# A change to a kernel

A Trainium2 kernel in raw Bass for eight cores. Each change is traced through the code before it is run; then its result is given, and at the end why.

## The inputs

From the reference program:

~~~python
D_MODEL = 1024
BATCH = 8
SEQ = 2048
DEPTH = 2
PLE_DIM = 256
HEAD_DIM = 64
DA_HEADS = 4
DA_V = 2 * HEAD_DIM
DA_QK = DA_HEADS * 2 * HEAD_DIM
DA_WIDTH = DA_HEADS * DA_V
MLA_HEADS = 8
MLA_NOPE = 64
MLA_ROPE = 32
MLA_V = 64
MLA_Q_RANK = 256
MLA_KV_RANK = 128
MLA_WIDTH = MLA_HEADS * MLA_V
SW_HEADS = 8
SW_KV_HEADS = 2
SW_GROUP = SW_HEADS // SW_KV_HEADS
SW_WINDOW = 128
SW_WIDTH = SW_HEADS * HEAD_DIM
N_BRANCHES = 3
REL_BUCKETS = 32
REL_MAX_DIST = 128
BIAS_HEADS = DA_HEADS + SW_HEADS
Q_BLOCK = 128
ROPE_THETA = 10000.0
EPS = 1e-6
NEG = -1e30
IN_SIZES = (DA_QK, DA_QK, DA_WIDTH, DA_WIDTH,
            MLA_Q_RANK, MLA_KV_RANK, MLA_ROPE, MLA_WIDTH,
            SW_HEADS * HEAD_DIM, SW_KV_HEADS * HEAD_DIM, SW_KV_HEADS * HEAD_DIM, SW_WIDTH,
            N_BRANCHES * D_MODEL)
IN_TOTAL = sum(IN_SIZES)
def setup_inputs(seed: int = 0) -> dict:
    key = jax.random.key(seed)
    ks = jax.random.split(key, 24)
    f32 = jnp.float32
    def nrm(k, shape, scale):
        return jax.random.normal(k, shape, f32) * scale
    def gain(k, shape):
        return 1.0 + 0.05 * jax.random.normal(k, shape, f32)
    start = jax.random.randint(ks[2], (BATCH, 1), 0, 4096, dtype=jnp.int32)
    positions = start + jnp.arange(SEQ, dtype=jnp.int32)[None, :]
    return {
        "x": nrm(ks[0], (BATCH, SEQ, D_MODEL), 1.0),
        "p": nrm(ks[1], (DEPTH, BATCH, SEQ, PLE_DIM), 1.0),
        "positions": positions,
        "rel_bias": nrm(ks[3], (REL_BUCKETS, BIAS_HEADS), 0.3),
        "norm_pre": gain(ks[4], (DEPTH, D_MODEL)),
        "norm_post": gain(ks[5], (DEPTH, D_MODEL)),
        "w_in": nrm(ks[6], (DEPTH, D_MODEL, IN_TOTAL), D_MODEL ** -0.5),
        "da_lambda": nrm(ks[7], (DEPTH, 4, HEAD_DIM), 0.1),
        "da_subln": gain(ks[8], (DEPTH, DA_V)),
        "mla_q_norm": gain(ks[9], (DEPTH, MLA_Q_RANK)),
        "mla_w_qb": nrm(ks[10], (DEPTH, MLA_Q_RANK, MLA_HEADS * (MLA_NOPE + MLA_ROPE)), MLA_Q_RANK ** -0.5),
        "mla_kv_norm": gain(ks[11], (DEPTH, MLA_KV_RANK)),
        "mla_w_kvb": nrm(ks[12], (DEPTH, MLA_KV_RANK, MLA_HEADS * (MLA_NOPE + MLA_V)), MLA_KV_RANK ** -0.5),
        "sw_sinks": nrm(ks[13], (DEPTH, SW_HEADS), 0.5),
        "w_br_a": nrm(ks[14], (DEPTH, DA_WIDTH, D_MODEL), DA_WIDTH ** -0.5),
        "w_br_b": nrm(ks[15], (DEPTH, MLA_WIDTH, D_MODEL), MLA_WIDTH ** -0.5),
        "w_br_c": nrm(ks[16], (DEPTH, SW_WIDTH, D_MODEL), SW_WIDTH ** -0.5),
        "w_out": nrm(ks[17], (DEPTH, D_MODEL, D_MODEL), D_MODEL ** -0.5),
        "w_ple_gate": nrm(ks[18], (DEPTH, D_MODEL, D_MODEL), D_MODEL ** -0.5),
        "w_ple_proj": nrm(ks[19], (DEPTH, PLE_DIM, D_MODEL), PLE_DIM ** -0.5),
    }
~~~

## The kernel

This version passes the check below. Parts that the changes do not touch are left out, as marked.

~~~python
import math
import numpy as np
import ml_dtypes
import concourse.bass as bass
import concourse.mybir as mybir
from concourse.ap import AP
from concourse.bass_utils import run_bass_kernel_spmd
F32 = mybir.dt.float32
BF16 = mybir.dt.bfloat16
I32 = mybir.dt.int32
U8 = mybir.dt.uint8
AF = mybir.ActivationFunctionType
ALU = mybir.AluOpType
AX = mybir.AxisListType
S_ = 2048
D_ = 1024
NT = 16
NL = 2
# ... lines 19 to 21 left out
OFF = dict(a_q=0, a_k=512, a_v=1024, a_z=1536, b_lat=2048, b_z=2464,
           c_q=2976, c_k=3488, c_v=3616, c_z=3744, g=4256)
SCB = 96.0 ** -0.5
class Sem:
# ... lines 26 to 31 left out
    def mark(self, *key, by=1):
        self.n += by
        self.table[key] = self.n
        return by
# ... lines 36 to 45 stand in the diff
        + [("c", hd, s) for hd in C_HEADS for s in range(4)])
NJ = len(JOBS)
NA = 64
NB = 128
def pieces(job):
    st, hd, s = job
    if st == "c":
# ... lines 53 to 82 stand in the diff
    heads = []
    for st, hd, s in JOBS:
        if (st, hd) not in heads:
            heads.append((st, hd))
    for hk in heads:
# ... lines 88 to 97 left out
        for n, p, w in slots:
# ... lines 99 to 121 stand in the diff
    nc = bass.Bass("TRN2", target_bir_lowering=False)
    def DI(name, shape, dt):
        return nc.dram_tensor(name, list(shape), dt, kind="ExternalInput")
# ... lines 125 to 147 left out
    out_d = nc.dram_tensor("out", [S_, D_], F32, kind="ExternalOutput")
    scr_d = nc.dram_tensor("scr", [12, 383], F32, kind="Internal")
    bc_d = nc.dram_tensor("bc_scr", [128, 2 * 8 * 256], BF16, kind="Internal")
    xs_d = nc.dram_tensor("x_scr", [S_, D_], F32, kind="Internal")
    u_d = nc.dram_tensor("u_scr", [12, 128, S_], BF16, kind="Internal")
    ARENA = 212736
    arena = nc.alloc_sbuf_tensor("arena", [128, ARENA], U8)
    top = [0]
# ... lines 156 to 169 left out
    def f32(*shape): return alloc(shape, F32, 4)
    def b16(*shape): return alloc(shape, BF16, 2)
    def i32(*shape): return alloc(shape, I32, 4)
    def vf32(off, *shape): return view(off, shape, F32, 4)
    def vb16(off, *shape): return view(off, shape, BF16, 2)
    ps_t = nc.alloc_psum_tensor("ps", [128, 8, 512], F32)
    def PS(b, n=512): return ps_t[:, b, 0:n]
# ... lines 177 to 180 left out
    def sem(name):
        s = Sem(nc, name, seen)
        sems.append(s)
        return s
# ... lines 185 to 194 left out
    s_nw = sem("newton_step")
# ... lines 196 to 201 left out
    s_wz = sem("dma_weights_z")
    s_wl = sem("dma_weights_latent")
    s_wu = sem("dma_weights_latent_up")
    s_S = sem("scores")
    s_T = sem("scores_in_sbuf")
    s_P = sem("probs")
    s_W = sem("probs_merged")
# ... lines 209 to 215 stand in the diff
    s_pw = sem("pool_step")
# ... lines 217 to 219 left out
    s_kvT = sem("dma_kv_latent_transposed")
# ... lines 221 to 234 stand in the diff
    s_uz = sem("krope_tokens")
# ... lines 236 to 264 left out
    maskB = b16(128)
    maskZ = b16(128)
    stat = f32(64)
# ... lines 268 to 273 stand in the diff
    rsA = f32(16)
# ... lines 275 to 293 left out
    bC0 = b16(2, 8, 256)
# ... lines 295 to 307 stand in the diff
    krm = [vf32(o_tr + 1024 * i, NT, 16) for i in range(4)]
    lamb = vf32(o_tr, 256)
    fT = vf32(o_tr + 1024, 128)
    o_stg = top[0]
# ... lines 312 to 331 stand in the diff
    o_l = top[0]
    q_tm = b16(NT, 128)
    latqT = b16(2, S_)
# ... lines 335 to 344 stand in the diff
    y2 = b16(8, S_)
    m_y = top[0]
    WG = [b16(8, 3, 128), b16(8, 3, 128)]
    WB = [b16(4, 3, 128), b16(4, 3, 128)]
# ... lines 349 to 354 left out
    top[0] = m_y
# ... lines 356 to 362 left out
    hn = [b16(D_), b16(D_)]
    yj = [b16(D_), b16(D_), b16(D_)]
    V2 = [PSP(0), PSP(2)]
# ... lines 366 to 400 stand in the diff
            out += AFTER[(n - 1, len(pieces(JOBS[n - 1])) - 1)]
        if n < NJ:
# ... lines 403 to 408 left out
    TPOS = {u: i for i, u in enumerate(TMPU)}
    PAIR = {}
    np_ = 0
# ... lines 412 to 423 stand in the diff
        for s in dma:
# ... lines 425 to 431 left out
        for hd in range(12):
# ... lines 433 to 494 left out
    def pe_attention(pe, l):
        pair_free = {}
        o_free = {}
        piece_no = [0]
        def project(u):
# ... lines 500 to 504 left out
            ring = ring_key(u)
# ... lines 506 to 512 stand in the diff
                    mm = pe.matmul(PS(b), w[:, kc, :], hT[:, kc, tb * 512:(tb + 1) * 512], start=kc == 0, stop=kc == 7)
            elif kind == "av":
                t = u[1]
                if t == 0:
# ... lines 517 to 525 stand in the diff
                        mm = pe.matmul(PS(b)[:, t2 * 256:(t2 + 1) * 256], hT[:, kc, t * 128:(t + 1) * 128], Wz[:, kc, :],
                                       start=kc == 0, stop=kc == 7)
            elif kind == "lat":
# ... lines 529 to 566 left out
        def scores(n, p):
# ... lines 568 to 595 left out
            for half in range((w + 511) // 512):
# ... lines 597 to 601 left out
                if near < b:
# ... lines 603 to 606 left out
                    else:
                        mm = pe.matmul(ps[:, near - a:b - a], ident, maskB[:, near - i * 128:b - i * 128],
                                       start=False, stop=True, skip_group_check=True)
            mm.then_inc(s_S.h, s_S.mark(l, n, p))
# ... lines 611 to 669 stand in the diff
            np_ = len(pieces(JOBS[n])) if n < NJ else 1
            for p in range(np_):
                if n < NJ:
# ... lines 673 to 692 left out
    def act_attention(act, l):
        def finish(u):
# ... lines 695 to 705 left out
            elif kind == "ck":
                ins = act.activation(out=kr[0][:, u[1] * 512:(u[1] + 1) * 512], in_=PS(b), func=AF.Copy)
            elif kind == "av":
# ... lines 709 to 715 stand in the diff
                if t > 0:
                    act.wait_ge(s_st.h, s_st.at(l, t - 1))
                act.activation(out=sqj[:, 0:256], in_=PS(b)[:, 0:256], func=AF.Square, accum_out=sql[:, t:t + 1])
# ... lines 719 to 729 left out
            elif kind == "bq":
                if u == ("bq", 0, 0):
                    act.wait_ge(s_uz.h, s_uz.at(l))
                ins = act.activation(out=ta[:, 0:384], in_=PS(b)[:, 0:384], func=AF.Copy)
            elif kind == "bk":
                if u[1] == 0 and u[2] == 0:
# ... lines 736 to 763 stand in the diff
            if st == "a":
                for m in range(2):
                    act.wait_ge(s_T.h, s_T.at(l, n, last - 1 + m))
                    buf = SB[s_slots(n)[m]]
                    dcol = d0[:, hd % 2, s:s + 1] if m == 0 else d1[:, n % 4:n % 4 + 1]
                    ins = act.activation(out=buf[:, 0:N], in_=buf[:, 0:N], func=AF.Exp, scale=-1.0,
                                         bias=mn[:, 4 * (n % 4) + 2 * m + (last // 2):4 * (n % 4) + 2 * m + (last // 2) + 1], accum_out=dcol)
# ... lines 771 to 780 stand in the diff
            bank = 4 + gi % 2
            half = (s // 8) % 2
            act.wait_ge(s_V.h, s_V.at(l, n))
# ... lines 784 to 876 left out
    def dve_attention(dve, l):
        def minima(n):
# ... lines 879 to 887 left out
            for p, (m, c0, w) in enumerate(pieces(JOBS[n])):
                dve.wait_ge(s_S.h, s_S.at(l, n, p))
                if c0 == 0:
                    if st == "a" and n >= 2 and m == 0:
                        dve.wait_ge(s_W.h, s_W.at(l, n - 2))
                    if st == "b":
# ... lines 894 to 900 stand in the diff
                    start = mn[:, k:k + 1]
# ... lines 902 to 906 left out
        def merge(n):
# ... lines 908 to 913 left out
            if n >= 4:
                dve.wait_ge(s_W.h, s_W.at(l, n - 4))
            dve.reciprocal(out=rc, in_=d1[:, n % 4:n % 4 + 1]).then_inc(s_nw.h, s_nw.mark())
            dve.wait_ge(s_nw.h, s_nw.n)
# ... lines 918 to 927 stand in the diff
            half = s // 8
            dve.wait_ge(s_O.h, s_O.at(l, n // 4))
            dve.wait_ge(s_nw.h, s_nw.n)
# ... lines 931 to 933 left out
            dve.scalar_tensor_tensor(out=nc_[:, 0:8], in0=dd, scalar=EPS, in1=dd, op0=ALU.mult, op1=ALU.mult).then_inc(s_nw.h, s_nw.mark())
            dve.wait_ge(s_nw.h, s_nw.n)
# ... lines 936 to 954 stand in the diff
        dve.scalar_tensor_tensor(out=fT[:, 64:128], in0=lamb[:, 128:192], scalar=1.0, in1=lamb[:, 192:256], op0=ALU.mult, op1=ALU.mult,
                                 accum_out=stat[:, 37:38]).then_inc(s_lm.h, s_lm.mark(l, "dots"))
# ... lines 957 to 963 left out
        for n in range(NSLOT):
# ... lines 965 to 968 left out
            for j in DUE.get(n - 2, []):
# ... lines 970 to 980 stand in the diff
                dve.tensor_scalar(out=nv[:, 16:32], in0=sql[:, 16:32], scalar1=1.0 / 128.0, scalar2=EPS, op0=ALU.mult, op1=ALU.add
                                  ).then_inc(s_nw.h, s_nw.mark())
# ... lines 983 to 1007 left out
        dve.tensor_scalar(out=w1, in0=ang, scalar1=1.0 / (2.0 * math.pi), scalar2=MAGIC, op0=ALU.mult, op1=ALU.add).then_inc(s_setv.h, s_setv.mark("r0"))
# ... lines 1009 to 1034 left out
        for hd in range(12):
# ... lines 1036 to 1110 left out
    def pool_attention(pool, l):
        def w_in(dst, c0, ncols):
            return pool.dma_start(out=dst, in_=AP(win_d, l * D_ * IN_TOTAL + c0, [[IN_TOTAL, 128], [128 * IN_TOTAL, 8], [1, ncols]]))
        def own():
# ... lines 1115 to 1123 stand in the diff
            e = RING[r]
            slot = r % NRING
            w = WR[slot]
            s = s_wr[slot]
            if r >= NRING:
                pool.wait_ge(s_pj.h, s_pj.at(l, RING[r - NRING] + (3,)))
            if e[0] == "cq":
# ... lines 1131 to 1141 stand in the diff
            if kind in ("az", "bz", "cz"):
                pool.tensor_tensor(out=tb_, in0=tb_, in1=ta, op=ALU.mult).then_inc(s_pw.h, s_pw.mark())
                pool.wait_ge(s_pw.h, s_pw.n)
                if kind == "az":
# ... lines 1146 to 1148 left out
                    pool.tensor_tensor(out=szg[u[1]][:, 2 * u[2]:2 * u[2] + 2, :].rearrange("p t (h c) -> p (t h) c", c=128),
# ... lines 1150 to 1159 stand in the diff
                    pool.wait_ge(s_row.h, s_row.at(l, "rows"))
# ... lines 1161 to 1171 left out
            elif kind == "bq":
# ... lines 1173 to 1192 left out
                pool.tensor_tensor(out=q4[:, :, 64:80], in0=r[0], in1=r[1], op=ALU.subtract)
                pool.tensor_tensor(out=q4[:, :, 80:96], in0=r[2], in1=r[3], op=ALU.add).then_inc(s_post.h, s_post.mark(l, u))
# ... lines 1195 to 1206 stand in the diff
            pool.wait_ge(s_post.h, s_post.n)
# ... lines 1208 to 1215 left out
        def a_u(n):
# ... lines 1217 to 1226 left out
            if half == 0 and hd > 0:
                pool.wait_ge(s_uT.h, s_uT.at(l, hd - 1))
            for e in range(2):
                t0 = (8 if e == 0 else 0) + 4 * half
# ... lines 1231 to 1260 stand in the diff
        pool.dma_start(out=wkvb, in_=AP(wkvb_d, l * 128 * 1024, [[1024, 128], [1, 1024]])).then_inc(s_wu.h, s_wu.mark(l, by=16))
        for u in FIRST:
            post(u)
        for n in range(NSLOT):
            if n <= NJ:
                for u in units_before(n):
                    post(u)
# ... lines 1268 to 1291 stand in the diff
            pool_attention(pool, l)
# ... lines 1293 to 1332 left out
    def sp_attention(sp, l):
        def row(out, in_):
# ... lines 1335 to 1356 stand in the diff
                sp.wait_ge(s_post.h, s_post.at(l, u))
# ... lines 1358 to 1372 left out
        for n in range(NSLOT):
# ... lines 1374 to 1380 left out
            for j in DUE.get(n - 4, []):
                st, hd, s = JOBS[j]
                if st == "a" and s == 15:
# ... lines 1384 to 1386 left out
                    sp.dma_start_transpose(out=stg[0].rearrange("p (a b) -> p a b", b=128), in_=u_tm.rearrange("p a b -> p (a b)")
                                           ).then_inc(s_uT.h, s_uT.mark(l, hd, by=16))
            for j in DUE.get(n - 5, []):
                st, hd, s = JOBS[j]
# ... lines 1391 to 1403 stand in the diff
# ... lines 1404 to 1421 left out
        sp.dma_start(out=gpre0, in_=bcast_row(npre_d, 0, D_)).then_inc(s_row.h, s_row.mark("gpre0", by=16))
# ... lines 1423 to 1426 left out
        sp.dma_start(out=scr_d.ap(), in_=tvec[0:12, :]).then_inc(s_scr.h, s_scr.mark("t", by=16))
        sp.wait_ge(s_scr.h, s_scr.at("t"))
        sp.dma_start(out=Thk, in_=AP(scr_d, 0, [[1, 128], [383, 12], [1, 256]])).then_inc(s_scr.h, s_scr.mark("thk", by=16))
# ... lines 1430 to 1433 left out
        sp.dma_start(out=bc_d.ap(), in_=bC0.rearrange("p a b c -> p (a b c)")).then_inc(s_bcd.h, s_bcd.mark(by=16))
# ... lines 1435 to 1508 left out
    half = 16
# ... lines 1510 to 1539 left out
~~~

## The check

Each version is built for the chip and then run in the instruction-level simulator with its race detector on. The run must end, and the outputs must be finite and agree with the reference within bounds. A version can fail by a data race, a semaphore race, a deadlock, NaN or inf, wrong values, a read of memory that it has not written, or a refusal by the build. The simulator fills memory that was never written with NaN and refuses most reads of bytes that still belong to an earlier tile.

## Change 1, to the kernel above

~~~diff
--- before.py
+++ after.py
@@ -36,10 +36,7 @@
     def at(self, *key):
         return self.seen.get(key, 1)
 def tile_of(st, s):
-    if st == "a":
-        return 8 + s // 2 if s % 2 == 0 else s // 2
-    g = 4 + (s // 2) // 2 if (s // 2) % 2 == 0 else (s // 2) // 2
-    return 2 * g + s % 2
+    return 8 + s // 2 if s % 2 == 0 else s // 2
 C_HEADS = [0, 4, 1, 5, 2, 6, 3, 7]
 JOBS = ([("a", hd, s) for hd in range(4) for s in range(16)]
         + [("b", hd, s) for hd in range(8) for s in range(16)]
@@ -53,30 +50,26 @@
         return [(0, 0, 1024)]
     n = (tile_of(st, s) + 1) * 128
     return [(m, c0, min(1024, n - c0)) for c0 in range(0, n, 1024) for m in range(2 if st == "a" else 1)]
+def four(*k):
+    return [k + (i,) for i in range(4)]
+def eight(*k):
+    return [k + (i,) for i in range(8)]
 UNITS = {
-    ("a", 0): [("av", t) for t in range(16)] + [("az", 0, i) for i in range(8)] + [("aq", 1, i) for i in range(4)]
-    + [("ak", 1, i) for i in range(4)],
-    ("a", 1): [("aq", 2, i) for i in range(4)] + [("ak", 2, i) for i in range(4)] + [("az", 1, i) for i in range(8)],
-    ("a", 2): [("lat", t) for t in range(16)] + [("aq", 3, i) for i in range(4)] + [("ak", 3, i) for i in range(4)]
-    + [("kv", i) for i in range(4)],
-    ("a", 3): [("bq", 0, i) for i in range(4)] + [("bk", 0, i) for i in range(4)] + [("bv", 0, i) for i in range(4)],
+    ("a", 0): [("av", t) for t in range(16)] + eight("az", 0) + four("aq", 1) + four("ak", 1),
+    ("a", 1): four("aq", 2) + four("ak", 2) + eight("az", 1),
+    ("a", 2): [("lat", t) for t in range(16)] + four("aq", 3) + four("ak", 3) + four("kv"),
+    ("a", 3): four("bq", 0) + four("bk", 0) + four("bv", 0) + eight("bz", 0),
+    ("b", 0): four("bq", 1) + four("bk", 1),
+    ("b", 1): four("bq", 2) + four("bk", 2) + four("bv", 1) + eight("bz", 1)[:4],
+    ("b", 2): four("bq", 3) + four("bk", 3) + eight("bz", 1)[4:],
+    ("b", 3): four("bq", 4) + four("bk", 4) + four("bv", 2),
+    ("b", 4): four("bq", 5) + four("bk", 5),
+    ("b", 5): four("bq", 6) + four("bk", 6) + four("bv", 3) + eight("cz", 0)[:4],
+    ("b", 6): four("bq", 7) + four("bk", 7) + eight("cz", 0)[4:],
+    ("b", 7): eight("cz", 1) + four("cv") + four("ck") + four("cq", 0),
+    ("c", 0): four("cq", 1), ("c", 4): [], ("c", 1): four("cq", 2), ("c", 5): [],
+    ("c", 2): four("cq", 3), ("c", 6): [], ("c", 3): [], ("c", 7): [],
 }
-for h_ in range(8):
-    UNITS[("b", h_)] = [("bz", h_ // 2, i) for i in range(4)] if h_ % 2 == 0 else []
-    if h_ < 7:
-        UNITS[("b", h_)] += [("bq", h_ + 1, i) for i in range(4)] + [("bk", h_ + 1, i) for i in range(4)]
-        if h_ % 2 == 1:
-            UNITS[("b", h_)] += [("bv", (h_ + 1) // 2, i) for i in range(4)]
-UNITS[("b", 7)] += ([("cv", i) for i in range(4)] + [("ck", i) for i in range(4)] + [("cq", 0, i) for i in range(4)]
-                    + [("cz", 0, i) for i in range(4)])
-UNITS[("c", 0)] = [("cq", 1, i) for i in range(4)]
-UNITS[("c", 4)] = [("cz", 2, i) for i in range(4)]
-UNITS[("c", 1)] = [("cq", 2, i) for i in range(4)]
-UNITS[("c", 5)] = []
-UNITS[("c", 2)] = [("cz", 1, i) for i in range(4)]
-UNITS[("c", 6)] = [("cq", 3, i) for i in range(4)] + [("cz", 3, i) for i in range(4)]
-UNITS[("c", 3)] = []
-UNITS[("c", 7)] = []
 FIRST = [("aq", 0, i) for i in range(4)] + [("ak", 0, i) for i in range(4)]
 def spread():
     after = {}
@@ -99,23 +92,19 @@
             run += w
             due = min(len(units), int(math.ceil(len(units) * run / total)))
             if hk == ("a", 0):
-                due = max(due, (4, 8, 12, 14, 16)[min(n, 4)])
+                due = max(due, (3, 6, 8, 10)[min(n, 3)])
             if (n, p) == slots[-1][:2]:
                 due = len(units)
             after[(n, p)] = units[done:due]
             done = due
     return after
 AFTER = spread()
-LAG = {"a": 3, "b": 2, "c": 2}
-DUE = {}
-for n_, (st_, hd_, s_) in enumerate(JOBS):
-    if st_ == "b" and s_ % 2 == 0:
-        continue
-    DUE.setdefault(n_ + LAG[st_], []).append(n_)
-NSLOT = NJ + 6
-RING = ([(nm, hd) for hd in range(4) for nm in ("aq", "ak")] + [("bz", p) for p in range(3)]
-        + [("bz", 3), ("cv",), ("ck",), ("cq", 0), ("cz", 0), ("cq", 1), ("cz", 2), ("cq", 2), ("cz", 1), ("cq", 3), ("cz", 3)])
+LAG = 4
+DUE = {n_ + LAG: [n_] for n_ in range(NJ)}
+NSLOT = NJ + LAG + 4
+RING = [(nm, hd) for hd in range(4) for nm in ("aq", "ak")] + [("cv",), ("ck",)] + [("cq", g) for g in range(4)]
 NRING = 3
+ZSEQ = [(nm, half) for nm in ("az", "bz", "cz") for half in range(2)]
 def ring_key(u):
     return u[:-1] if u[:-1] in RING else None
 def emit(seen):
@@ -209,7 +198,7 @@
     s_PT = [sem("dma_probs_transposed_%d" % i) for i in range(4)]
     s_V = sem("pv_done")
     s_O = sem("o_copied")
-    s_Od = sem("o_scaled")
+    s_Od = sem("u_bc")
     s_pj = sem("projected")
     s_ev = sem("projection_copied")
     s_post = sem("projection_finished")
@@ -221,14 +210,13 @@
     s_krT = sem("dma_krope_transposed")
     s_kr1 = sem("krope_second_copy")
     s_qT = [sem("dma_q_transposed_%d" % i) for i in range(2)]
-    s_on = sem("ones_set")
     s_cvp = sem("window_v_ready")
     s_bcl = sem("dma_window_bias_back")
     s_sk = sem("sink_in_bias")
     s_ra = sem("row_scale_a")
     s_ua = sem("u_a")
     s_uT = sem("dma_u_transposed")
-    s_u = sem("u_bc")
+    s_uB = [sem("dma_u_bc_transposed_%d" % i) for i in range(2)]
     s_ud = [sem("dma_u_out_%d" % i) for i in range(2)]
     s_lm = sem("lambda_step")
     s_le = sem("lambda_exp")
@@ -268,6 +256,8 @@
     mn = f32(16)
     mn4 = f32(2, 4)
     d0 = f32(2, 16)
+    dB = f32(32)
+    rdB = f32(4)
     d1 = f32(4)
     cc = f32(8)
     sqA = f32(16)
@@ -295,13 +285,20 @@
     gpre0 = f32(D_); hn0 = [b16(D_), b16(D_)]; junk0 = b16(D_)
     top[0] = M0
     SB = [f32(2048), f32(2048), f32(1024), f32(1024)]
+    o_v = top[0]
+    b16(12288)
+    v_all = [vb16(o_v, NT, 256), vb16(o_v + 8192, NT, 256)]
+    Wv = vb16(o_v + 16384, 8, 512)
+    Ocp = [vf32(o_v + 16384, 8, 128), vf32(o_v + 20480, 8, 128)]
+    vB = [vb16(o_v + 4096 * p, NT, 128) for p in range(4)]
+    UB = [vb16(o_v + 16384 + 4096 * p, NT, 128) for p in range(2)]
+    o_y = top[0]
     PB = [b16(2048), b16(2048), b16(1024), b16(1024)]
-    o_pt = top[0]
-    b16(6144)
-    PTA = [vb16(o_pt, 16, 128), vb16(o_pt + 8192, 8, 128), vb16(o_pt + 4096, 16, 128), vb16(o_pt + 10240, 8, 128)]
-    PTB = [vb16(o_pt, 16, 256), vb16(o_pt + 8192, 8, 256)]
+    PT = [b16(16, 128), b16(16, 128), b16(8, 128), b16(8, 128)]
     qr = [b16(S_), b16(S_)]
+    o_kr = top[0]
     kr = [b16(S_), b16(S_)]
+    o_wr = top[0]
     WR = [b16(8, 128) for _ in range(NRING)]
     o_tr = top[0]
     TR = [[f32(512), f32(512)], [f32(512), f32(512)]]
@@ -312,20 +309,11 @@
     b16(4096)
     stg = [vb16(o_stg, S_), vb16(o_stg + 4096, S_)]
     u_tm = vb16(o_stg + 4096, NT, 128)
-    o_v = top[0]
-    b16(12288)
-    v_all = [vb16(o_v, NT, 256), vb16(o_v + 8192, NT, 256)]
-    Wv = vb16(o_v + 16384, 8, 512)
-    Ocp = [vf32(o_v + 16384, 8, 128), vf32(o_v + 20480, 8, 128)]
-    vB = [vb16(o_v + 6144 * p, NT, 192) for p in range(4)]
+    o_wz = top[0]
+    Wz = b16(8, 256)
     o_sz = top[0]
-    b16(8192)
-    szg = [vb16(o_sz, NT, 256), vb16(o_sz + 8192, NT, 256)]
-    rd = [vf32(o_sz + 8192, 512), vf32(o_sz + 10240, 512)]
-    tt = [vf32(o_sz + 12288, 512), vf32(o_sz + 14336, 512)]
-    szB = [vb16(o_sz, S_), vb16(o_sz + 4096, S_)]
+    szg = [b16(NT, 256), b16(NT, 256)]
     o_g = top[0]
-    Wz = b16(8, 256)
     Wlat = b16(8, 416)
     krraw = f32(NT, 32)
     bC = vb16(o_g, 2, 8, 256)
@@ -335,10 +323,9 @@
     kvT = b16(S_)
     wqb = b16(2, 768)
     wkvb = b16(1024)
-    cv = vb16(o_l, NT, 320)
-    cvp = vb16(o_l + 10240, NT, 320)
-    cvall = vb16(o_l, 2 * NT * 320)
-    assert top[0] - o_l >= 20480
+    cv = vb16(o_l, NT, 128)
+    cvp = vb16(o_l + 4096, NT, 128)
+    szC1 = vb16(o_l + 8192, NT, 256)
     hnq = [b16(256), b16(256)]
     top[0] = M0
     uT = b16(12, S_)
@@ -366,35 +353,26 @@
     G2 = PSP(4)
     P2 = PSP(6)
     def lam_init(l): return 0.8 - 0.6 * math.exp(-0.3 * l)
+    def slot4(n):
+        return (0, 2, 1, 3)[n % 4]
     def s_slots(n):
-        st, hd, s = JOBS[n]
-        if st == "a":
+        if JOBS[n][0] == "a":
             return (0, 1) if n % 2 == 0 else (2, 3)
-        return ((n - NA) % 4,) if st == "b" else ()
-    def p_slot(n):
-        st = JOBS[n][0]
-        return (0, 2, 1, 3)[n % 4] if st == "a" else n % 4 if st == "b" else 2 + n % 2
-    def pt_user(n):
-        st = JOBS[n][0]
-        if st == "a":
-            return ("a", n % 4)
-        if st == "b":
-            return ("b", ((n - NA) // 2) % 2)
-        return ("c", n % 2)
-    def pt_prev(n):
-        st = JOBS[n][0]
-        if st == "a":
-            return n - 4 if n >= 4 else None
-        if st == "b":
-            q = (n - NA) // 2
-            return (62, 63)[q] if q < 2 else NA + 2 * (q - 2) + 1
-        return NA + NB - 1 if n - NA - NB < 2 else n - 2
-    def p_prev(n):
-        if JOBS[n][0] == "c":
-            return NA + NB - 2 + n % 2 if n - NA - NB < 2 else n - 2
-        if NA <= n < NA + 4:
-            return (60, 62, 61, 63)[n - NA]
-        return n - 4 if n >= 4 else None
+        return (slot4(n),)
+    def wait_turned(h, l, n):
+        if n >= 4:
+            h.wait_ge(s_PT[n % 4].h, s_PT[n % 4].at(l, n - 4))
+    def gate_of(st, hd):
+        return (szC1 if st == "c" and hd >= 4 else szg[hd // 4]), (hd % 4) * 64
+    def side_of(st, hd):
+        return (hd // 2) % 2 if st == "b" else hd // 4
+    def chunk_of(st, hd):
+        return {"a": hd, "b": 4 + hd // 2, "c": 8 + hd // 2}[st]
+    def d_col(n):
+        return (n - NA) % 32 if JOBS[n][0] == "b" else (n % 8) * 4
+    FILL = [[], []]
+    for st_, hd_ in [("b", h_) for h_ in range(0, 8, 2)] + [("c", h_) for h_ in C_HEADS if h_ % 2 == 0]:
+        FILL[side_of(st_, hd_)].append(chunk_of(st_, hd_))
     def units_before(n):
         out = []
         if n > 0:
@@ -412,12 +390,6 @@
     for n_ in range(NJ):
         PAIR[n_] = 2 * (np_ % 2)
         np_ += len(pieces(JOBS[n_]))
-    def b_bank(n):
-        i = tile_of("b", JOBS[n][2])
-        return (4 if i // 4 >= 2 else 5), i // 4
-    B_LAST = {5: 2, 7: 0, 13: 3, 15: 1}
-    BCJ = [j for n_ in range(NSLOT) for j in DUE.get(n_, []) if JOBS[j][0] == "c" or (JOBS[j][0] == "b" and JOBS[j][2] in B_LAST)]
-    BCI = {j: k for k, j in enumerate(BCJ)}
     BAR = {}
     def stage_end(h, e, *dma):
         BAR[e] = BAR.get(e, 0) + 1
@@ -506,7 +478,7 @@
             if ring is not None and u[-1] == 0:
                 slot = RING.index(ring) % NRING
                 pe.wait_ge(s_wr[slot].h, s_wr[slot].at(l, ring))
-            if kind in ("aq", "ak", "bz", "cz", "ck", "cq"):
+            if kind in ("aq", "ak", "ck", "cq"):
                 w = WR[RING.index(ring) % NRING]
                 tb = u[-1]
                 for kc in range(8):
@@ -517,9 +489,9 @@
                     pe.wait_ge(s_wv.h, s_wv.at(l))
                 for kc in range(8):
                     mm = pe.matmul(PS(b), hT[:, kc, t * 128:(t + 1) * 128], Wv[:, kc, :], start=kc == 0, stop=kc == 7)
-            elif kind == "az":
+            elif kind in ("az", "bz", "cz"):
                 if u[2] == 0:
-                    pe.wait_ge(s_wz.h, s_wz.at(l, u[1]))
+                    pe.wait_ge(s_wz.h, s_wz.at(l, u[:2]))
                 for t2 in range(2):
                     t = 2 * u[2] + t2
                     for kc in range(8):
@@ -611,59 +583,39 @@
             pair_free[pair] = (s_T, (l, n, p))
         def product(n):
             st, hd, s = JOBS[n]
+            bank = 4 + (n % 2 if st == "c" else (n // 4) % 2)
+            if bank in o_free and (st == "c" or n % 4 == 0):
+                fs, fk = o_free[bank]
+                pe.wait_ge(fs.h, fs.at(*fk))
+            pt = PT[slot4(n)]
+            pe.wait_ge(s_PT[n % 4].h, s_PT[n % 4].at(l, n))
             if st == "a":
-                bank = 4 + (n // 4) % 2
-                if n % 4 == 0 and bank in o_free:
-                    fs, fk = o_free[bank]
-                    pe.wait_ge(fs.h, fs.at(*fk))
                 i = tile_of(st, s)
-                pt = PTA[n % 4]
-                pe.wait_ge(s_PT[n % 4].h, s_PT[n % 4].at(l, n))
                 if hd == 0:
                     pe.wait_ge(s_ev.h, s_ev.at(l, ("av", i)))
                 for j in range(i + 1):
                     mm = pe.matmul(PS(bank)[:, (n % 4) * 128:(n % 4 + 1) * 128], pt[:, j, :],
                                    v_all[hd // 2][:, j, (hd % 2) * 128:(hd % 2 + 1) * 128], start=j == 0, stop=j == i)
-                mm.then_inc(s_V.h, s_V.mark(l, n))
-                if n % 4 == 3:
-                    o_free[bank] = (s_O, (l, n // 4))
+                o_free[bank] = (s_O, (l, n // 4))
             elif st == "b":
                 i = tile_of(st, s)
-                bank, i4 = b_bank(n)
-                if i % 4 == 1 and bank in o_free:
-                    fs, fk = o_free[bank]
-                    pe.wait_ge(fs.h, fs.at(*fk))
-                pt = PTB[((n - NA) // 2) % 2]
-                pe.wait_ge(s_PT[(n - 1) % 4].h, s_PT[(n - 1) % 4].at(l, n - 1))
-                pe.wait_ge(s_PT[n % 4].h, s_PT[n % 4].at(l, n))
-                if s == 1:
+                if s == 0:
                     pe.wait_ge(s_ev.h, s_ev.at(l, ("bv", hd // 2, 3)))
-                    pe.wait_ge(s_on.h, s_on.at(l, "b", hd // 2))
-                c0 = (i % 4 - 1) * 128
-                v = vB[hd // 2][:, :, (hd % 2) * 64:(hd % 2) * 64 + 128]
-                for j in range(i):
-                    pe.matmul(PS(bank)[:, c0:c0 + 256], v[:, j, :], pt[:, j, :], start=j == 0, stop=j == i - 1)
-                pe.matmul(PS(bank)[:, c0 + 128:c0 + 256], v[:, i, :], pt[:, i, 128:256], start=False, stop=True, skip_group_check=True
-                          ).then_inc(s_V.h, s_V.mark(l, n))
-                if s in B_LAST:
-                    o_free[bank] = (s_Od, (l, st, hd, i4))
+                for j in range(i + 1):
+                    mm = pe.matmul(PS(bank)[:, (n % 4) * 64:(n % 4 + 1) * 64], pt[:, j, :],
+                                   vB[hd // 2][:, j, (hd % 2) * 64:(hd % 2 + 1) * 64], start=j == 0, stop=j == i)
+                o_free[bank] = (s_Od, (l, st, hd, s // 4))
             else:
-                bank = 4 + n % 2
-                if bank in o_free:
-                    fs, fk = o_free[bank]
-                    pe.wait_ge(fs.h, fs.at(*fk))
-                pt = PTA[1 + 2 * (n % 2)]
-                pe.wait_ge(s_PT[n % 4].h, s_PT[n % 4].at(l, n))
                 if hd == 0 and s == 0:
                     pe.wait_ge(s_cvp.h, s_cvp.at(l))
-                kvh, odd = hd // 4, hd % 2
-                w0 = kvh * 128 + (0 if odd else 64)
+                k0 = (hd // 4) * 64
                 for i4 in range(4):
                     i = 4 * s + i4
-                    pe.matmul(PS(bank)[:, i4 * 128:(i4 + 1) * 128], cvp[:, max(i - 1, 0), w0:w0 + 128], pt[:, 2 * i4, :], start=True, stop=False)
-                    mm = pe.matmul(PS(bank)[:, i4 * 128:(i4 + 1) * 128], cv[:, i, w0:w0 + 128], pt[:, 2 * i4 + 1, :], start=False, stop=True)
-                mm.then_inc(s_V.h, s_V.mark(l, n))
+                    o = PS(bank)[:, i4 * 64:(i4 + 1) * 64]
+                    pe.matmul(o, pt[:, 2 * i4, :], cvp[:, max(i - 1, 0), k0:k0 + 64], start=True, stop=False)
+                    mm = pe.matmul(o, pt[:, 2 * i4 + 1, :], cv[:, i, k0:k0 + 64], start=False, stop=True)
                 o_free[bank] = (s_Od, (l, st, hd, s))
+            mm.then_inc(s_V.h, s_V.mark(l, n))
         for u in FIRST:
             project(u)
         for n in range(NSLOT):
@@ -709,7 +661,7 @@
                 for pr_ in range(2):
                     ins = act.activation(out=v_all[pr_][:, u[1], :], in_=PS(b)[:, pr_ * 256:(pr_ + 1) * 256], func=AF.Copy)
             elif kind in ("az", "bz", "cz"):
-                act.activation(out=ta, in_=PS(b), func=AF.Copy)
+                act.activation(out=ta, in_=PS(b), func=AF.Copy, scale=1.0 if kind == "az" else 0.5)
                 ins = act.activation(out=tb_, in_=PS(b), func=AF.Tanh, scale=0.5)
             elif kind == "lat":
                 t = u[1]
@@ -736,28 +688,24 @@
                     act.wait_ge(s_krT.h, s_krT.at(l))
                 ins = act.activation(out=kr[u[1] % 2][0:64, u[2] * 512:(u[2] + 1) * 512], in_=PS(b)[0:64, :], func=AF.Copy)
             elif kind == "bv":
-                if u[2] == 0:
-                    act.wait_ge(s_on.h, s_on.at(l, "b", u[1]))
-                dst = vB[u[1]][:, 4 * u[2]:4 * u[2] + 4, :].rearrange("p t (a b) -> p t a b", b=64)[:, :, 0:3:2, :]
-                ins = act.activation(out=dst, in_=PS(b).rearrange("p (t a b) -> p t a b", a=2, b=64), func=AF.Copy)
+                ins = act.activation(out=vB[u[1]][:, 4 * u[2]:4 * u[2] + 4, :], in_=PS(b).rearrange("p (t a) -> p t a", a=128), func=AF.Copy)
             else:
                 if u[1] == 0:
-                    act.wait_ge(s_on.h, s_on.at(l, "c"))
+                    act.wait_ge(s_qT[1].h, s_qT[1].at(l, 7))
                 for full in (cvp, cv):
-                    dst = full[:, 4 * u[1]:4 * u[1] + 4, :].rearrange("p t (a b) -> p t a b", b=64)[:, :, 1:4:2, :]
-                    ins = act.activation(out=dst, in_=PS(b).rearrange("p (t a b) -> p t a b", a=2, b=64), func=AF.Copy)
+                    ins = act.activation(out=full[:, 4 * u[1]:4 * u[1] + 4, :], in_=PS(b).rearrange("p (t a) -> p t a", a=128), func=AF.Copy)
             ins.then_inc(s_ev.h, s_ev.mark(l, u))
         def probs(n):
             st, hd, s = JOBS[n]
             last = len(pieces(JOBS[n])) - 1
             if st == "c":
                 act.wait_ge(s_T.h, s_T.at(l, n, 0))
-                prev = p_prev(n)
-                act.wait_ge(s_PT[prev % 4].h, s_PT[prev % 4].at(l, prev))
+                wait_turned(act, l, n)
                 src = PSP(PAIR[n]).rearrange("p (a b) -> p a b", b=256)
-                dst = PB[p_slot(n)].rearrange("p (a b) -> p a b", b=256)
+                dst = PB[slot4(n)].rearrange("p (a b) -> p a b", b=256)
                 for i4 in range(4):
-                    ins = act.activation(out=dst[:, i4, :], in_=src[:, i4, :], func=AF.Exp, scale=-1.0, bias=mn4[:, n % 2, i4:i4 + 1])
+                    ins = act.activation(out=dst[:, i4, :], in_=src[:, i4, :], func=AF.Exp, scale=-1.0, bias=mn4[:, n % 2, i4:i4 + 1],
+                                         accum_out=dB[:, d_col(n) + i4:d_col(n) + i4 + 1])
                 ins.then_inc(s_P.h, s_P.mark(l, n))
                 return
             N = (tile_of(st, s) + 1) * 128
@@ -771,10 +719,9 @@
                 ins.then_inc(s_P.h, s_P.mark(l, n))
             else:
                 act.wait_ge(s_T.h, s_T.at(l, n, last))
-                prev = p_prev(n)
-                act.wait_ge(s_PT[prev % 4].h, s_PT[prev % 4].at(l, prev))
-                act.activation(out=PB[p_slot(n)][:, 0:N], in_=SB[s_slots(n)[0]][:, 0:N], func=AF.Exp, scale=-1.0,
-                               bias=mn[:, 4 * (n % 4) + last:4 * (n % 4) + last + 1]).then_inc(s_P.h, s_P.mark(l, n))
+                wait_turned(act, l, n)
+                act.activation(out=PB[slot4(n)][:, 0:N], in_=SB[s_slots(n)[0]][:, 0:N], func=AF.Exp, scale=-1.0,
+                               bias=mn[:, 4 * (n % 4) + last:4 * (n % 4) + last + 1], accum_out=dB[:, d_col(n):d_col(n) + 1]).then_inc(s_P.h, s_P.mark(l, n))
         def o_copy(n):
             st, hd, s = JOBS[n]
             gi = n // 4
@@ -894,7 +841,7 @@
                         if n - NA >= 4:
                             dve.wait_ge(s_P.h, s_P.at(l, n - 4))
                         else:
-                            dve.wait_ge(s_W.h, s_W.at(l, 62 + (n - NA) // 2))
+                            dve.wait_ge(s_W.h, s_W.at(l, 62 + n % 2))
                     start = 3.0e38
                 else:
                     k = 4 * (n % 4) + 2 * m + c0 // 1024 - 1
@@ -918,10 +865,8 @@
             dve.scalar_tensor_tensor(out=c, in0=d0[:, hd % 2, s:s + 1], scalar=stat[:, 40:41], in1=rc, op0=ALU.mult, op1=ALU.mult
                                      ).then_inc(s_nw.h, s_nw.mark())
             dve.wait_ge(s_nw.h, s_nw.n)
-            prev = p_prev(n)
-            if prev is not None:
-                dve.wait_ge(s_PT[prev % 4].h, s_PT[prev % 4].at(l, prev))
-            dve.scalar_tensor_tensor(out=PB[p_slot(n)][:, 0:N], in0=b[:, 0:N], scalar=c, in1=a[:, 0:N], op0=ALU.mult, op1=ALU.add
+            wait_turned(dve, l, n)
+            dve.scalar_tensor_tensor(out=PB[slot4(n)][:, 0:N], in0=b[:, 0:N], scalar=c, in1=a[:, 0:N], op0=ALU.mult, op1=ALU.add
                                      ).then_inc(s_W.h, s_W.mark(l, n))
         def a_scale(n):
             st, hd, s = JOBS[n]
@@ -936,19 +881,31 @@
             dve.scalar_tensor_tensor(out=nv[:, 0:8], in0=sqA[:, 8 * half:8 * half + 8], scalar=1.0 / 128.0, in1=nc_[:, 0:8], op0=ALU.mult, op1=ALU.add
                                      ).then_inc(s_nw.h, s_nw.mark("rows", l, hd, half))
             rsqrt_steps(dve, rsA[:, 8 * half:8 * half + 8], 8, 0, s_ra, l, hd, half)
-        def bc_scale(n, k, q4, bank):
+        def bc_scale(n):
             st, hd, s = JOBS[n]
-            r0 = (hd % 2) * 64
-            z0 = 64 - r0
+            q4 = s // 4 if st == "b" else s
+            side = side_of(st, hd)
+            z, z0 = gate_of(st, hd)
+            bank = 4 + (n % 2 if st == "c" else (n // 4) % 2)
             dve.wait_ge(s_V.h, s_V.at(l, n))
-            if k >= 2:
-                dve.wait_ge(s_u.h, s_u.at(l, k - 2))
-            else:
-                dve.wait_ge(s_ua.h, s_ua.at(l, 3, 1))
-            dve.reciprocal(out=rd[k % 2][r0:r0 + 64, :], in_=PS(bank)[z0:z0 + 64, :]).then_inc(s_nw.h, s_nw.mark())
+            if q4 == 0 and hd % 4 == 0:
+                dve.wait_ge(s_post.h, s_post.at(l, (st + "z", hd // 4, 7)))
+            if q4 == 0 and hd % 2 == 0:
+                k = FILL[side].index(chunk_of(st, hd))
+                if k > 0:
+                    dve.wait_ge(s_uB[side].h, s_uB[side].at(l, FILL[side][k - 1]))
+                else:
+                    dve.wait_ge(s_ua.h, s_ua.at(l, 3, 1))
             dve.wait_ge(s_nw.h, s_nw.n)
-            dve.tensor_tensor(out=tt[k % 2][r0:r0 + 64, :], in0=PS(bank)[r0:r0 + 64, :], in1=rd[k % 2][r0:r0 + 64, :], op=ALU.mult
-                              ).then_inc(s_Od.h, s_Od.mark(l, st, hd, q4))
+            dve.wait_ge(s_Od.h, s_Od.n)
+            c = d_col(n - 3 if st == "b" else n)
+            dve.reciprocal(out=rdB, in_=dB[:, c:c + 4]).then_inc(s_nw.h, s_nw.mark())
+            dve.wait_ge(s_nw.h, s_nw.n)
+            for k in range(4):
+                i = tile_of(st, s - 3 + k) if st == "b" else 4 * s + k
+                ins = dve.scalar_tensor_tensor(out=UB[side][:, i, (hd % 2) * 64:(hd % 2 + 1) * 64], in0=PS(bank)[:, k * 64:(k + 1) * 64],
+                                               scalar=rdB[:, k:k + 1], in1=z[:, i, z0:z0 + 64], op0=ALU.mult, op1=ALU.mult)
+            ins.then_inc(s_Od.h, s_Od.mark(l, st, hd, q4))
         dve.wait_ge(s_row.h, s_row.at(l, "rows"))
         dve.scalar_tensor_tensor(out=fT[:, 0:64], in0=lamb[:, 0:64], scalar=1.0, in1=lamb[:, 64:128], op0=ALU.mult, op1=ALU.mult,
                                  accum_out=stat[:, 36:37])
@@ -970,11 +927,8 @@
                 if JOBS[j][0] == "a" and j % 8 == 7:
                     a_scale(j)
             for j in DUE.get(n - 1, []):
-                if JOBS[j][0] == "b" and JOBS[j][2] in B_LAST:
-                    bank, i4 = b_bank(j)
-                    bc_scale(j, BCI[j], i4, bank)
-                elif JOBS[j][0] == "c":
-                    bc_scale(j, BCI[j], JOBS[j][2], 4 + j % 2)
+                if JOBS[j][0] == "c" or (JOBS[j][0] == "b" and j % 4 == 3):
+                    bc_scale(j)
             if n <= NJ and ("lat", 15) in units_before(n):
                 dve.wait_ge(s_st.h, s_st.at(l, 15))
                 dve.tensor_scalar(out=nv[:, 0:16], in0=sql[:, 0:16], scalar1=1.0 / 256.0, scalar2=EPS, op0=ALU.mult, op1=ALU.add).then_inc(s_nw.h, s_nw.mark())
@@ -1115,9 +1069,7 @@
             pool.wait_ge(s_post.h, s_post.n)
             pool.wait_ge(s_pw.h, s_pw.n)
             pool.wait_ge(s_ua.h, s_ua.n)
-            pool.wait_ge(s_on.h, s_on.n)
             pool.wait_ge(s_cvp.h, s_cvp.n)
-            pool.wait_ge(s_u.h, s_u.n)
         def load_ring(r):
             if r >= len(RING):
                 return
@@ -1131,11 +1083,14 @@
                 for kvh in range(2):
                     w_in(w[:, :, kvh * 64:(kvh + 1) * 64], OFF["c_q"] + kvh * 256 + e[1] * 64, 64).then_inc(s.h, s.mark(l, e, by=16))
             else:
-                c0 = {"aq": OFF["a_q"], "ak": OFF["a_k"], "bz": OFF["b_z"], "cz": OFF["c_z"], "ck": OFF["c_k"], "cv": OFF["c_v"]}[e[0]]
+                c0 = {"aq": OFF["a_q"], "ak": OFF["a_k"], "ck": OFF["c_k"], "cv": OFF["c_v"]}[e[0]]
                 w_in(w, c0 + (e[1] * 128 if len(e) > 1 else 0), 128).then_inc(s.h, s.mark(l, e, by=16))
+        def load_z(k):
+            if k < len(ZSEQ):
+                nm, half = ZSEQ[k]
+                w_in(Wz, OFF[nm[0] + "_z"] + 256 * half, 256).then_inc(s_wz.h, s_wz.mark(l, ZSEQ[k], by=16))
         def post(u):
             kind = u[0]
-            pool.wait_ge(s_u.h, s_u.n)
             if u in TPOS:
                 ta, tb_ = TR[TPOS[u] % 2]
                 pool.wait_ge(s_ev.h, s_ev.at(l, u))
@@ -1150,10 +1105,13 @@
                                        in0=tb_.rearrange("p (a b) -> p a b", b=128), in1=gsub.unsqueeze(1).broadcast_to([128, 4, 128]),
                                        op=ALU.mult).then_inc(s_post.h, s_post.mark(l, u))
                 else:
-                    dst = szB[u[1] % 2 if kind == "bz" else u[1] // 2]
-                    pool.wait_ge(s_ua.h, s_ua.n)
-                    pool.wait_ge(s_u.h, s_u.n)
-                    pool.tensor_tensor(out=dst[:, u[2] * 512:(u[2] + 1) * 512], in0=tb_, in1=ta, op=ALU.add).then_inc(s_post.h, s_post.mark(l, u))
+                    dst = szC1 if u[:2] == ("cz", 1) else szg[u[1]]
+                    if u[:2] == ("cz", 0) and u[2] == 0:
+                        pool.wait_ge(s_Od.h, s_Od.at(l, "b", 3, 3))
+                    if u[0] == "bz":
+                        pool.wait_ge(s_ua.h, s_ua.n)
+                    pool.tensor_tensor(out=dst[:, 2 * u[2]:2 * u[2] + 2, :].rearrange("p t c -> p (t c)"), in0=tb_, in1=ta, op=ALU.add
+                                       ).then_inc(s_post.h, s_post.mark(l, u))
             elif kind == "lat":
                 t = u[1]
                 if t == 0:
@@ -1195,12 +1153,12 @@
             elif u == ("cv", 3):
                 pool.wait_ge(s_ev.h, s_ev.at(l, u))
                 own()
-                pool.memset(cvp[0:1, :, :].rearrange("p t (a b) -> p t a b", b=64)[:, :, 1:4:2, :], 0.0).then_inc(s_cvp.h, s_cvp.mark(l))
+                pool.memset(cvp[0:1, :, :], 0.0).then_inc(s_cvp.h, s_cvp.mark(l))
             if ring_key(u) is not None and u[-1] == 3:
                 load_ring(RING.index(ring_key(u)) + NRING)
-            if u == ("az", 0, 7):
+            if kind in ("az", "bz", "cz") and u[2] == 7:
                 pool.wait_ge(s_pj.h, s_pj.at(l, u))
-                w_in(Wz, OFF["a_z"] + 256, 256).then_inc(s_wz.h, s_wz.mark(l, 1, by=16))
+                load_z(ZSEQ.index(u[:2]) + 1)
         def krope():
             x1, x2 = krraw[:, :, 0:16], krraw[:, :, 16:32]
             pool.wait_ge(s_ev.h, s_ev.at(l, ("lat", 15)))
@@ -1231,30 +1189,10 @@
                 ins = pool.tensor_tensor(out=u_tm[:, t0:t0 + 4, :], in0=o[:, :, e, :],
                                          in1=szg[hd // 2][:, t0:t0 + 4, (hd % 2) * 128:(hd % 2 + 1) * 128], op=ALU.mult)
             ins.then_inc(s_ua.h, s_ua.mark(l, hd, half))
-        def bc_u(j):
-            st, hd, s = JOBS[j]
-            k = BCI[j]
-            q4 = b_bank(j)[1] if st == "b" else s
-            r0 = (hd % 2) * 64
-            side = (hd // 2) % 2 if st == "b" else hd // 4
-            pool.wait_ge(s_Od.h, s_Od.at(l, st, hd, q4))
-            own()
-            pair = (st, hd // 2)
-            if pair not in started:
-                started[pair] = True
-                if last_out[side] is not None:
-                    pool.wait_ge(s_ud[side].h, s_ud[side].at(l, last_out[side]))
-                elif side == 1:
-                    pool.wait_ge(s_uT.h, s_uT.at(l, 3))
-                last_out[side] = 4 + hd // 2 if st == "b" else 8 + hd // 2
-            pool.tensor_tensor(out=stg[side][r0:r0 + 64, q4 * 512:(q4 + 1) * 512], in0=tt[k % 2][r0:r0 + 64, :],
-                               in1=szB[side][r0:r0 + 64, q4 * 512:(q4 + 1) * 512], op=ALU.mult).then_inc(s_u.h, s_u.mark(l, k))
-        started = {}
-        last_out = [3, None]
         load_ring(0)
         load_ring(1)
         w_in(Wv, OFF["a_v"], 512).then_inc(s_wv.h, s_wv.mark(l, by=16))
-        w_in(Wz, OFF["a_z"], 256).then_inc(s_wz.h, s_wz.mark(l, 0, by=16))
+        load_z(0)
         load_ring(2)
         w_in(Wlat, OFF["b_lat"], 416).then_inc(s_wl.h, s_wl.mark(l, by=16))
         pool.dma_start(out=wqb, in_=AP(wqb_d, l * 256 * 768, [[768, 128], [128 * 768, 2], [1, 768]])).then_inc(s_wu.h, s_wu.mark(l, by=16))
@@ -1268,24 +1206,8 @@
             for j in DUE.get(n - 3, []):
                 if JOBS[j][0] == "a" and j % 8 == 7:
                     a_u(j)
-            for j in DUE.get(n - 2, []):
-                if j in BCI:
-                    bc_u(j)
-            if n == 36:
-                pool.wait_ge(s_V.h, s_V.at(l, 31))
-                pool.memset(vB[0][:, :, 64:128], 2.0).then_inc(s_on.h, s_on.mark(l, "b", 0))
             if n == 50:
                 krope()
-            if n == NA + 8:
-                pool.wait_ge(s_V.h, s_V.at(l, 63))
-                pool.wait_ge(s_ua.h, s_ua.n)
-                for p in range(1, 4):
-                    pool.memset(vB[p][:, :, 64:128], 2.0).then_inc(s_on.h, s_on.mark(l, "b", p))
-            if n == NA + 113:
-                pool.wait_ge(s_S.h, s_S.at(l, NA + 112, 0))
-                pool.wait_ge(s_qT[1].h, s_qT[1].at(l, 7))
-                own()
-                pool.memset(cvall, 2.0).then_inc(s_on.h, s_on.mark(l, "c"))
     def pool_program(pool):
         stage_end(pool, "pool")
         for l in range(NL):
@@ -1335,22 +1257,14 @@
             sp.dma_start(out=out, in_=in_).then_inc(s_row.h, s_row.mark(l, "rows", by=16))
         def turn_probs(n):
             st, hd, s = JOBS[n]
-            slot = PB[p_slot(n)]
-            prev = pt_prev(n)
-            if prev is not None:
-                sp.wait_ge(s_V.h, s_V.at(l, prev))
-            if st == "c":
+            if n >= 4:
+                sp.wait_ge(s_V.h, s_V.at(l, n - 4))
+            if st == "a":
+                sp.wait_ge(s_W.h, s_W.at(l, n))
+            else:
                 sp.wait_ge(s_P.h, s_P.at(l, n))
-                out, nb = PTA[1 + 2 * (n % 2)], 8
-            else:
-                nb = tile_of(st, s) + 1
-                if st == "a":
-                    sp.wait_ge(s_W.h, s_W.at(l, n))
-                    out = PTA[n % 4][:, 0:nb, :]
-                else:
-                    sp.wait_ge(s_P.h, s_P.at(l, n))
-                    out = PTB[((n - NA) // 2) % 2][:, 0:nb, (n % 2) * 128:(n % 2 + 1) * 128]
-            sp.dma_start_transpose(out=out, in_=slot[:, 0:nb * 128]).then_inc(s_PT[n % 4].h, s_PT[n % 4].mark(l, n, by=16))
+            nb = 8 if st == "c" else tile_of(st, s) + 1
+            sp.dma_start_transpose(out=PT[slot4(n)][:, 0:nb, :], in_=PB[slot4(n)][:, 0:nb * 128]).then_inc(s_PT[n % 4].h, s_PT[n % 4].mark(l, n, by=16))
         def unit_turn(u):
             if u[0] == "lat":
                 t = u[1]
@@ -1391,13 +1305,24 @@
                 if st == "a" and s == 15:
                     sp.wait_ge(s_uT.h, s_uT.at(l, hd))
                     sp.dma_start(out=u_d.ap()[hd], in_=stg[0]).then_inc(s_ud[0].h, s_ud[0].mark(l, hd, by=16))
+            for j in DUE.get(n - 2, []):
+                st, hd, s = JOBS[j]
+                if st != "a" and hd % 2 == 1 and s == (15 if st == "b" else 3):
+                    side = side_of(st, hd)
+                    ch = chunk_of(st, hd)
+                    k = FILL[side].index(ch)
+                    sp.wait_ge(s_Od.h, s_Od.at(l, st, hd, 3))
+                    if k > 0:
+                        sp.wait_ge(s_ud[side].h, s_ud[side].at(l, FILL[side][k - 1]))
+                    sp.dma_start_transpose(out=stg[side].rearrange("p (a b) -> p a b", b=128), in_=UB[side].rearrange("p a b -> p (a b)")
+                                           ).then_inc(s_uB[side].h, s_uB[side].mark(l, ch, by=16))
             for j in DUE.get(n - 3, []):
                 st, hd, s = JOBS[j]
-                if j in BCI and hd % 2 == 1 and s == (15 if st == "b" else 3):
-                    side = (hd // 2) % 2 if st == "b" else hd // 4
-                    chunk = (4 if st == "b" else 8) + hd // 2
-                    sp.wait_ge(s_u.h, s_u.at(l, BCI[j]))
-                    sp.dma_start(out=u_d.ap()[chunk], in_=stg[side]).then_inc(s_ud[side].h, s_ud[side].mark(l, chunk, by=16))
+                if st != "a" and hd % 2 == 1 and s == (15 if st == "b" else 3):
+                    side = side_of(st, hd)
+                    ch = chunk_of(st, hd)
+                    sp.wait_ge(s_uB[side].h, s_uB[side].at(l, ch))
+                    sp.dma_start(out=u_d.ap()[ch], in_=stg[side]).then_inc(s_ud[side].h, s_ud[side].mark(l, ch, by=16))
             if n == 51:
                 sp.wait_ge(s_uz.h, s_uz.at(l))
                 sp.wait_ge(s_S.h, s_S.at(l, 47, len(pieces(JOBS[47])) - 1))
~~~

### Trace

1. Hunks in order, no judgement.
- `tile_of`: one rule for a and b. `four`/`eight`/`UNITS`: bz, cz become eight token-major units per half; cq3 moves to head c2.
- `spread`: head a0 floors are now (3, 6, 8, 10). `LAG = 4` for all jobs; `RING` has 14 entries; `ZSEQ` orders the six gate loads.
- Semaphores: `s_on`, `s_u` go, `s_uB` comes. `dB`, `rdB` are added.
- Layout: v region moved; `PT` replaces `PTA`/`PTB`; `vB` 4096 bytes each; `UB` over `Wv`/`Ocp`; `Wz` leaves the `o_g` area; `szC1`, `cv`, `cvp` at `o_l`.
- Helpers `slot4`, `wait_turned`, `gate_of`, `side_of`, `d_col`, `FILL`.
- PE: gates through `Wz`; products with probabilities stationary, banks 4 and 5.
- ACT: scaled gate copy, plain bv/cv copies, `accum_out` into `dB`. DVE: new `bc_scale` writes `UB`.
- Pool: `load_z`, new gate posts, `bc_u` and the ones memsets removed. SP: `turn_probs` simplified; `UB` transposed into `stg`, then stored to `u_d`.

2. Tile sizes. Even s gives tile 8 + s//2, up to 16 blocks; odd s at most 8. `slot4` sends even n to slots 0 and 1 (2048 columns) and odd n to 2 and 3 (1024). Since NA = 64 the parities agree. A c job uses 1024 columns and 8 blocks, which fits every slot. Closed.

3. Is V projected before head a0 needs it? Widths in blocks are 9, 1, 10, 2, 11, 3, 12, 4, 13 of 136. By these widths alone, with 32 units and the floor, 10 would be due after n=3, 12 after n=6, 13 after n=7, 16 after n=8. product(0) at slot 4 needs tile 8, product(2) at slot 6 tile 9, product(4) at slot 8 tile 10, product(8) at slot 12 tile 12. All are projected earlier in PE order. Closed.

4. P and PT reuse. `wait_turned` waits on `s_PT[n % 4].at(l, n - 4)`, the previous user of the same PB slot; SP waits `s_V.at(l, n - 4)` for PT, and `s_V` is marked at every product. For SB, jobs 64 to 67 take slots 0, 2, 1, 3, and `s_W.at(l, 62 + n % 2)` names job 62 for slots 0, 1 and job 63 for 2, 3. The wait of job 65 on 63 is distance two, the same as in the a jobs. Closed.

5. PSUM banks. Group n//4 alternates between 4 and 5. At n=64 bank 4 waits `s_O` of group 14; at n=192 bank 4 waits `s_Od` of the b group 184 to 187, and 193 waits on group 188 to 191. Accumulation groups inside a bank run one after another; `start` clears bits, not data, as the Trainium skill's PSUM page states. `scalar_tensor_tensor` has one PSUM tensor input and a bf16 SBUF output, which is legal. Closed.

6. `dB`. The b columns are (n-64) % 32, c columns 4*(n % 8). c job 199 takes 28 to 31, last read by bc_scale(191) at slot 196; the wait on `s_nw` after `reciprocal` precedes the DVE increments of `s_T` that ACT awaits. The ACT write reaches DVE through `s_P`, `s_PT`, `s_V`. The sink column is in the sum, while `cvp` row 0 is zeroed. Closed.

7. Gates. Scale 0.5 gives 0.5z*tanh(z/2) + 0.5z, replacing the factor 2.0 from the ones. `load_z` waits `s_pj` of unit 7; key `ZSEQ[k]` equals `u[:2]`. cz0 overwrites `szg[0]` after `s_Od.at(l, "b", 3, 3)`. bz0 follows the a_u reads by `s_ua.n`. `szC1` covers the upper half of `latqT` and `kvT`; their last PE readers are the b6 units, earlier on PE than the cz1 projection whose `s_ev` Pool awaits. Matmuls complete in program order by the Trainium skill's TensorE page. Closed.

8. The removed `s_on` wait on bv. `vB[0]` lies over `v_all[0]`, last read by product(31) at slot 35; bv 0 is projected in head a3, later on PE, and ACT follows that projection. `vB[2]` is written in b3, after product(63) at slot 67. Closed.

9. `UB` over `Ocp`. The first fill on each side waits `s_ua.at(l, 3, 1)`. Later fills wait `s_uB` of the earlier chunk. FILL is [4, 6, 8, 9] and [5, 7, 10, 11], in step with the job order. Closed.

10. `stg` as destination. Is its previous user finished? The removed `bc_u` carried `last_out = [3, None]`: the first fill of `stg[0]` waited `s_ud[0].at(l, 3)`, and the first of side 1 waited `s_uT.at(l, 3)`. The new writer is the SP transpose:
`if k > 0: sp.wait_ge(s_ud[side].h, ...)`.
For side 1, k = 0, `stg[1]` shares bytes with `u_tm`; SP itself waited `s_uT.at(l, hd)` for hd 3 before storing chunk 3, so that is ordered.

11. For side 0, k = 0 (chunk 4): SP issues `sp.dma_start(out=u_d.ap()[3], in_=stg[0])` at slot 63+4+5 = 72. Job 95 (head b1, s=15) brings `dma_start_transpose(out=stg[0]...)` at slot 95+4+2 = 101. Its waits are `s_Od.at(l, "b", 1, 3)` only. Does that chain contain the store's completion? `s_Od` comes from DVE, which waits `s_V`, `s_post`, `s_ua`, `s_nw`; none comes from `s_ud[0]`. The first printed wait on `s_ud[0]` after the store is that of chunk 6, after the write. Same queue is no order: the Trainium skill's DMA page says completion is not FIFO per issuing engine and names the completion semaphore as the author's ordering. So the store's read of `stg[0]` and the transpose's write have no printed wait on `s_ud[0]` between them. About thirty slots lie between them, so stale data is unlikely; it is likely a race of ordering. Some SP lines (1358 to 1372, 1404 to 1421) are left out and could hold a wait.

12. Remaining places. `bC` now covers `Wlat` and part of `krraw`; its reload is left out. cq3 into `qr[1]` during c2 follows the scores of heads 1 and 5 on PE. The `RING` order matches use order.

13. Weighing: data flow, slots, sums and gates close. One certain omission remains: the wait for chunk 3's store, dropped with `bc_u`, leaves `stg[0]` written with no printed wait on the DMA read. The forecast is a data race on `stg[0]`; the doubt is whether an unprinted wait or the detector's treatment of one queue covers it.

Verdict before the run: it fails with a data race (chance of passing: 36 in 100).

### Result

The version failed with a data race.

~~~text
RaceCondition: Single-core race (core 0)
WRITE(arena) without proper synchronization with prior op READ(arena) which is PE instruction #303, but this WRITE is only synchronized with PE instructions through #279.
Prior Instruction I-422 :  PE Matmult out=[dt.float32@ps_set+3584:[[4096, 128], [1, 512]]] in=[dt.bfloat16@arena_set+44672:[[106368, 128], [1, 512]], dt.bfloat16@arena_set+1920:[[106368, 128], [1, 128]]] start_tensor_calc=True stop_tensor_calc=False tile_size=(128, 128) tile_position=(0, 0) 
Current Instruction I-16598 : ACT Activation out=[dt.float32@arena_set+22336:[[53184, 128], [1, 512]]] in=[dt.float32@ps_set+2048:[[4096, 128], [1, 512]], 0, 1, 0] func=ActivationFunctionType.Copy  update:S[o_copied]++1
~~~

## Trying a fix

The write is ACT's `o_copy`: bank 4 (`ps_set+2048`) into `Ocp[0]`, byte 89344. The prior read, PE #303, is a first `av` matmul into bank 7 whose moving operand is `Wv` at byte 44672 * 2 = 89344. Of PE's work, `o_copy(3)` waits only for `s_V` of job 3, and the report has PE covered only through #279. With `LAG = 4`, `product(3)` is in slot 7. The changed floor `(3, 6, 8, 10)` leaves only 13 units due after job 6; `av` 13 to 15 follow. The old floor reached 16 at job 4. A repair can put all sixteen `av` before `product(3)`; adding 13 and 16 for jobs 4 and 5 does so without moving `Ocp`. Step 11's `stg[0]` gets a wait too, as a precaution: chunk 4's transpose waits for chunk 3's `s_ud[0]` count.

~~~diff
--- before.py
+++ after.py
@@ -93,5 +93,5 @@
             due = min(len(units), int(math.ceil(len(units) * run / total)))
             if hk == ("a", 0):
-                due = max(due, (3, 6, 8, 10)[min(n, 3)])
+                due = max(due, (3, 6, 8, 10, 13, 16)[min(n, 5)])
             if (n, p) == slots[-1][:2]:
                 due = len(units)
@@ -1315,4 +1315,6 @@
                     if k > 0:
                         sp.wait_ge(s_ud[side].h, s_ud[side].at(l, FILL[side][k - 1]))
+                    elif side == 0:
+                        sp.wait_ge(s_ud[0].h, s_ud[0].at(l, 3))
                     sp.dma_start_transpose(out=stg[side].rearrange("p (a b) -> p a b", b=128), in_=UB[side].rearrange("p a b -> p (a b)")
                                            ).then_inc(s_uB[side].h, s_uB[side].mark(l, ch, by=16))
~~~

All sixteen `av` projections are now due after job 5, so `s_V` of job 3 also covers every read of `Wv`. At most three are added per job, fewer than the four of the passing version, so a deadlock is unlikely. The `s_ud[0]` wait names a store that SP issued about thirty slots earlier. The main risk is a fault the first one hid, likely the unprinted reload of `bC`, which now overlaps part of `krraw`. Chance of passing: 66 in 100.

The patched version passed the check.

The pass confirms that finishing the `av` units by job 5 orders the `Wv` reads before `Ocp` is written; the patched version was not run on a chip. The patch cures that fault and gives up part of the slower `av` spread. "waits only for `s_V` of job 3" guesses at left-out lines: one wait of `o_copy` is printed.

## Why change 1 failed

The rule is the code's own overlay: `Ocp` may be written only after the last read of `Wv`. In the passing kernel the floor `(4, 8, 12, 14, 16)` kept it, with product(3) then at slot 6. PE program order plus `s_V` suffices, since matmuls complete in program order. A chip could be harmed: late projections could multiply by O data instead of weights (not run).

The trace in hindsight. The forecast of a data race was right, but its cause was not the one reported: steps 11 and 13 blamed `stg[0]`. Step 11's "Same queue is no order" is too broad as a general rule for a read followed by a write: by the DMA page, within one queue of one SDMA engine an earlier descriptor has finished reading when a later one completes. Across engines that alone gives no order. Step 3 had nearly the deciding counts, "13 after n=7, 16 after n=8", but tested only whether V arrived in time, not when `Wv` may be overwritten. Step 9 looked at `UB` over `Ocp` and did not ask about `Ocp` over `Wv`. Step 13 fails in "One certain omission remains": the unfinished `Wv` reads were missed, and the omission it named was not certain, since step 11 admitted that left-out SP lines could hold a wait. The patched version adds that wait, so its pass does not show whether `stg[0]` was a fault.

To carry over. When a change moves the reads of a buffer, or the overwrite, and that buffer shares bytes with a later one, count when the last read issues against the event the overwriting copy waits for, as with `Wv` and `Ocp`, and not just when the results are needed.
